# A change to a kernel

A Trainium2 kernel in Tile. Each change is traced through the code before it is run; then its result is given, and at the end why.

## The inputs

From the reference program:

~~~python
D_MODEL = 1024
BATCH = 1
SEQ = 2048
DEPTH = 1
HEAD_DIM = 64
ATT_GROUPS = ((128, 1), (512, 4), (2048, 16))
HEADS_PER_GROUP = 4
N_ATT_HEADS = HEADS_PER_GROUP * len(ATT_GROUPS)
ATT_WIDTH = N_ATT_HEADS * HEAD_DIM
ATT_MERGED = HEADS_PER_GROUP * HEAD_DIM
BLK = 128
POOL_WINDOWS = (2, 4, 8, 16)
POOL_GROUP_WIDTH = 3 * D_MODEL // 16
POOL_WIDTH = POOL_GROUP_WIDTH * len(POOL_WINDOWS)
D_FF = 4 * D_MODEL
N_IN = 3 * ATT_WIDTH + POOL_WIDTH + 2 * D_MODEL
NORM_EPS = 1e-6
ALIBI_MAX_BIAS = 8.0
kernel_name = "hybrid_dilated_attn_pool_gated_block"
_drawn_inputs = setup_inputs
def setup_inputs(seed: int = 0) -> dict:
    key = jax.random.key(seed)
    ks = jax.random.split(key, 12)
    f32 = jnp.float32
    def nrm(k, shape, fan_in):
        return jax.random.normal(k, shape, f32) * (fan_in ** -0.5)
    def gain(k, shape):
        return 1.0 + 0.02 * jax.random.normal(k, shape, f32)
    return {
        "x": jax.random.normal(ks[0], (BATCH, SEQ, D_MODEL), f32),
        "norm_mix_g": gain(ks[1], (DEPTH, D_MODEL)),
        "w_in": nrm(ks[2], (DEPTH, D_MODEL, N_IN), D_MODEL),
        "w_att_out": nrm(ks[3], (DEPTH, ATT_MERGED, D_MODEL), ATT_MERGED),
        "w_pool_grp": nrm(ks[4], (DEPTH, len(POOL_WINDOWS), POOL_GROUP_WIDTH, POOL_GROUP_WIDTH),
                          POOL_GROUP_WIDTH),
        "pool_scale": 1.0 + 0.1 * jax.random.normal(ks[5], (DEPTH, POOL_WIDTH), f32),
        "w_pool_out": nrm(ks[6], (DEPTH, POOL_WIDTH, D_MODEL), POOL_WIDTH),
        "w_out": nrm(ks[7], (DEPTH, D_MODEL, D_MODEL), D_MODEL),
        "norm_mlp_g": gain(ks[8], (DEPTH, D_MODEL)),
        "w_mlp_in": nrm(ks[9], (DEPTH, D_MODEL, D_FF), D_MODEL),
        "w_mlp_out": nrm(ks[10], (DEPTH, D_FF, D_MODEL), D_FF),
        "norm_final_g": gain(ks[11], (D_MODEL,)),
    }
def setup_inputs(seed=0):
    import zlib
    import numpy as np
    out = dict(_drawn_inputs(seed))
    spreads = {}
    factors = {'norm_mix_g': 4.755, 'norm_mlp_g': 9.392, 'norm_final_g': 8.002}
    for name, (base, spread) in spreads.items():
        noise = np.random.default_rng([zlib.crc32(name.encode()), seed]).standard_normal(out[name].shape)
        drawn = base * np.exp(spread * noise) if base else spread * noise
        out[name] = __import__('jax').numpy.asarray(drawn.astype(out[name].dtype))
    for name, factor in factors.items():
        out[name] = (out[name] * factor).astype(out[name].dtype)
    return out
~~~

## The kernel

This version passes the check below. Parts that the changes do not touch are left out, as marked.

~~~python
import math
from contextlib import ExitStack
import concourse.bass as bass
import concourse.tile as tile
from concourse import mybir
from concourse.masks import make_identity
from concourse._compat import with_exitstack
F32 = mybir.dt.float32
F32R = mybir.dt.float32r
AF = mybir.ActivationFunctionType
ALU = mybir.AluOpType
AX = mybir.AxisListType
PSUM = bass.MemoryType.PSUM
DRAM = bass.MemoryType.DRAM
P = 128
D = 1024
KD = D // P
SEQ = 2048
C = 512
NCH = SEQ // C
DFF = 4096
HD = 64
HPG = 4
NHEADS = 12
POOL_W = 768
EPS = 1e-6
MASKED = -1.0e30
SLOPES = [2.0 ** (-8.0 * (i + 1) / NHEADS) for i in range(NHEADS)]
DIL = (1, 4, 16)
POOL_SEGS = (
# ... lines 31 to 36 left out
)
H0 = 16
@with_exitstack
def trunk_kernel(ctx: ExitStack, tc, xt, w_qk, w_v, w_pz, w_grp, w_gates, w_att, w_pool, w_o, w_1, w_2, cols, out):
    nc = tc.nc
    const = ctx.enter_context(tc.tile_pool(name="const", bufs=1))
    dram = ctx.enter_context(tc.tile_pool(name="dram", bufs=1, space=DRAM))
    w_pzg_d = dram.tile([POOL_W // P, P, KD * P], F32, name="w_pzg_d")
    v_d = [dram.tile([SEQ, HPG * HD], F32, name=f"v_d{g}") for g in (1, 2)]
    o2_d = dram.tile([P, 2, SEQ], F32, name="o2_d")
    wts_d = dram.tile([NCH, 3, HPG, C], F32, name="wts_d")
    a_d = dram.tile([NCH, P, 2, C], F32, name="a_d")
    p_d = dram.tile([NCH, 6, P, C], F32, name="p_d")
    h_d = dram.tile([KD, P, SEQ], F32, name="h_d")
    ident = const.tile([P, P], F32, name="ident")
    make_identity(nc, ident)
    ones = const.tile([P, P], F32, name="ones")
    nc.vector.memset(ones, 1.0)
    colt = const.tile([P, 3 * KD + POOL_W // P], F32, name="colt")
    nc.sync.dma_start(colt, cols)
    g_mix, g_mlp, g_fin = colt[:, 0:KD], colt[:, KD:2 * KD], colt[:, 2 * KD:3 * KD]
    pscale = colt[:, 3 * KD:]
    steps = const.tile([P, 2 * P], F32, name="steps")
    nc.gpsimd.iota(steps, pattern=[[1, 2 * P]], base=-P, channel_multiplier=-1,
                   allow_small_or_imprecise_dtypes=True)
    nc.gpsimd.affine_select(steps, steps, pattern=[[-1, 2 * P]], compare_op=ALU.is_ge, fill=MASKED,
                            base=P, channel_multiplier=1)
    nc.gpsimd.affine_select(steps, steps, pattern=[[1, 2 * P]], compare_op=ALU.is_ge, fill=MASKED,
                            base=0, channel_multiplier=-1)
    inv_cnt = const.tile([P, 6, H0], F32, name="inv_cnt")
    nc.gpsimd.iota(inv_cnt, pattern=[[0, 6], [1, H0]], base=1, channel_multiplier=0,
                   allow_small_or_imprecise_dtypes=True)
    for i, segs in enumerate(POOL_SEGS):
        for p0, p1, w in segs:
            nc.vector.tensor_scalar_min(inv_cnt[p0:p1, i, :], inv_cnt[p0:p1, i, :], float(w))
    nc.vector.reciprocal(inv_cnt, inv_cnt)
    rstd = const.tile([P, SEQ], F32, name="rstd")
    rstd_col = const.tile([P, SEQ // P], F32, name="rstd_col")
    eps = const.tile([P, 1], F32, name="eps")
    nc.vector.memset(eps, EPS)
    negm2 = const.tile([P, 16 * HPG], F32, name="negm2")
    l2 = const.tile([P, 16 * HPG], F32, name="l2")
    io = ctx.enter_context(tc.tile_pool(name="io", bufs=1, reuse_waits="tile"))
    def pool_of(stack, name, **kw):
        return stack.enter_context(tc.tile_pool(name=name, bufs=1, reuse_waits="tile", **kw))
    def split_load(src, n, key, pool=None, tag="w", bufs=4, lo_on=None):
        raw = io.tile([P, n], F32, name=f"raw_{key}", tag="raw", bufs=3)
        nc.sync.dma_start(raw, src)
        hi = (pool or io).tile([P, n], F32R, name=f"hi_{key}", tag=tag + "hi", bufs=bufs)
        lo = (pool or io).tile([P, n], F32R, name=f"lo_{key}", tag=tag + "lo", bufs=bufs)
        nc.scalar.copy(hi, raw)
        (lo_on or nc.vector).tensor_sub(lo, raw, hi.bitcast(F32))
        return hi, lo
    def mm3(ps, terms):
        n = len(terms)
        for i, (lh, ll, rh, rl) in enumerate(terms):
            nc.tensor.matmul(ps, lh, rh, start=(i == 0), stop=False)
            nc.tensor.matmul(ps, lh, rl, start=False, stop=False)
            nc.tensor.matmul(ps, ll, rh, start=False, stop=(i == n - 1))
    def mm3_chunk(ps, w, u):
        (wh, wl), (uh, ul) = w, u
        mm3(ps, [(wh[:, k * P:(k + 1) * P], wl[:, k * P:(k + 1) * P], uh[k], ul[k]) for k in range(len(uh))])
    def ssq_to_rstd(pool, ps, ssq, dst, key, tags=("rs_v", "rs_y", "rs_t"), bufs=None):
        n = ssq.shape[-1]
        nc.tensor.matmul(ps, ones, ssq, start=True, stop=True)
        y = pool.tile([P, n], F32, name=f"y_{key}", tag=tags[0], bufs=bufs)
        nc.scalar.activation(y, ps, AF.Ln, scale=1.0 / D, bias=eps)
        nc.scalar.activation(y, y, AF.Exp, scale=-0.5)
        v = pool.tile([P, n], F32, name=f"var_{key}", tag=tags[1], bufs=bufs)
        nc.vector.tensor_scalar(v, ps, 1.0 / D, EPS, op0=ALU.mult, op1=ALU.add)
        t = pool.tile([P, n], F32, name=f"t_{key}", tag=tags[2], bufs=bufs)
        nc.vector.tensor_mul(t, y, y)
        nc.vector.tensor_mul(t, t, v)
        nc.vector.tensor_scalar(t, t, -0.5, 1.5, op0=ALU.mult, op1=ALU.add)
        nc.vector.tensor_mul(dst, y, t)
    def load_piece(src, key):
        t = io.tile([P, C], F32, name=f"x_{key}", tag="xk", bufs=4)
        nc.sync.dma_start(t, src)
        return t
    def load_x(c, k, key):
        return load_piece(xt[c, :, k, :], f"{key}_{k}")
    def normed(src, gain, rs, hi, lo, key, lo_on=None):
        u = io.tile([P, C], F32, name=f"u_{key}", tag="xu", bufs=2)
        nc.vector.scalar_tensor_tensor(u, src, gain, rs, op0=ALU.mult, op1=ALU.mult)
        nc.scalar.copy(hi, u)
        (lo_on or nc.vector).tensor_sub(lo, u, hi.bitcast(F32))
    xs = ExitStack()
    xpool = pool_of(xs, "xpool")
    def x_pair(key):
        return (xpool.tile([P, C], F32R, name=f"xh_{key}", tag="xh", bufs=9),
                xpool.tile([P, C], F32R, name=f"xl_{key}", tag="xl", bufs=8))
    def norm_x(c, key):
        his, los = [], []
        for k in range(KD):
            hi, lo = x_pair(f"{key}_{k}")
            normed(load_x(c, k, key), g_mix[:, k:k + 1], rstd[:, c * C:(c + 1) * C], hi, lo, f"{key}_{k}")
            his.append(hi)
            los.append(lo)
        return his, los
    def gained_x(c, key, ssq=None, pool=None):
        his, los = [], []
        for k in range(KD):
# ... lines 139 to 143 left out
            if ssq is not None:
                if k == 0:
                    nc.scalar.square(ssq, xk)
                else:
                    sq = pool.tile([P, C], F32, name=f"sq_{key}_{k}", tag="sq", bufs=2)
# ... lines 149 to 157 left out
    def ps_a1(key):
        return ps1.tile([P, C], F32, name=f"mm1_{key}", tag="mm1", bufs=8)
    folds = ExitStack()
    fold = pool_of(folds, "fold")
    for half in range(2):
        grp = fold.tile([96, 2, 2, 192], F32, name=f"grp{half}", tag="grp", bufs=2)
        nc.sync.dma_start(grp, w_grp[half])
        for quarter in range(4):
            wz = fold.tile([96, 2, 2, 256], F32, name=f"wz{half}_{quarter}", tag="wz", bufs=4)
            nc.sync.dma_start(wz, w_pz[half, quarter])
            for k in (2 * quarter, 2 * quarter + 1):
# ... lines 169 to 173 left out
                ev = fold.tile([P, 3, P], F32, name=f"pzg{half}_{k}", tag="pzg", bufs=6)
# ... lines 175 to 183 left out
    q2 = [g2pool.tile([P, 16, P], F32, name=f"q2_{hp}") for hp in range(2)]
    k2 = [g2pool.tile([P, 16, P], F32, name=f"k2_{hp}") for hp in range(2)]
    with ExitStack() as st:
        a1 = pool_of(st, "a1")
        wqk, wv = [], []
        for c in range(NCH):
            cs = slice(c * C, (c + 1) * C)
            ssq = a1.tile([P, C], F32, name=f"ssq{c}", tag="ssq", bufs=2)
# ... lines 192 to 221 left out
            for t in range(4):
                vt = a1.tile([P, 256], F32, name=f"v2n_{c}_{t}", tag="v2n", bufs=3)
# ... lines 224 to 231 left out
    def ps_mm(key):
        return psum.tile([P, C], F32, name=f"mm_{key}", tag="mm", bufs=3)
    def attn_block(g, q, ks, vs, negm, l, col, o_dst, key):
        nb = len(ks)
        W = nb * P
        st = steps[:, 2 * P - W:]
        ps_s = psum.tile([P, 2, C], F32, name=f"s_{key}", tag="s")
# ... lines 239 to 244 left out
        s = att.tile([P, HPG, 2 * P], F32, name=f"sb_{key}", tag="s", bufs=2)
# ... lines 246 to 253 left out
        ps_t = psum.tile([P, nb, C], F32, name=f"t_{key}", tag="t")
# ... lines 255 to 257 left out
        pt = att.tile([P, 2, C], F32, name=f"pt_{key}", tag="pt", bufs=2)
        nc.scalar.copy(pt[:, :nb], ps_t)
        ps_o = psum.tile([P, 2, P], F32, name=f"o_{key}", tag="o")
# ... lines 261 to 269 left out
    o2 = o2pool.tile([P, 2, SEQ], F32, name="o2")
    v2r = v_d[1].rearrange("(i r) c -> r i c", r=16)
    def attn_g2(r):
        v2 = o2pool.tile([P, 256], F32, name=f"v2_{r}", tag="v2", bufs=4)
        nc.sync.dma_start(v2, v2r[r])
        attn_block(2, [q2[hp][:, r, :] for hp in range(2)], [[k2[hp][:, r, :] for hp in range(2)]], [v2],
                   negm2, l2, r * HPG, o2.rearrange("p h (i r) -> p h r i", r=16)[:, :, r, :], f"g2_{r}")
    with ExitStack() as st:
        a2 = pool_of(st, "a2")
        zext = [a2.tile([P, H0 + C], F32, name=f"zext{n}") for n in range(6)]
        for n in range(6):
            nc.vector.memset(zext[n][:, :H0], 0.0)
        for c in range(NCH):
            u = gained_x(c, f"a2_{c}")
            for n in range(6):
# ... lines 285 to 294 left out
                pf = a2.tile([P, C], F32, name=f"pf_{c}_{n}", tag="pf", bufs=3)
# ... lines 296 to 298 left out
                while w < wmax:
                    rows = slice(min(p0 for p0, _, ww in POOL_SEGS[n] if ww > w), P)
                    s = a2.tile([P, H0 + C], F32, name=f"sum_{c}_{n}_{w}", tag="psum", bufs=2)
# ... lines 302 to 323 left out
    for c in range(NCH):
        u = xh, xl = norm_x(c, f"a3_{c}")
        ot, negm, ll = {}, {}, {}
        for g in (1, 0):
            qk = []
            for i in range(4):
# ... lines 330 to 332 left out
                t = a3p.tile([P, C], F32, name=f"qk_{c}_{g}_{i}", tag=f"q{g}" if i < 2 else f"k{g}",
# ... lines 334 to 342 left out
            for t in range(4):
# ... lines 344 to 347 left out
                vt = a3p.tile([P, 256], F32, name=f"v{g}n_{c}_{t}", tag=f"vn{g}", bufs=3 if g else 6)
# ... lines 349 to 353 left out
            if g:
                for r in range(4):
                    vt = a3p.tile([P, 256], F32, name=f"v1_{c}_{r}", tag="v1", bufs=9)
# ... lines 357 to 359 left out
            ot[g] = mg.tile([P, 2, C], F32, name=f"ot_{c}_{g}", tag=f"ot{g}", bufs=1)
            negm[g] = mg.tile([P, 4 * HPG], F32, name=f"negm_{c}_{g}", tag=f"negm{g}", bufs=2)
            ll[g] = mg.tile([P, 4 * HPG], F32, name=f"l_{c}_{g}", tag=f"l{g}", bufs=2)
# ... lines 363 to 381 left out
        nm = mg.tile([HPG, 3, C], F32, name=f"nm_{c}", tag="nm")
        lr = mg.tile([HPG, 3, C], F32, name=f"lr_{c}", tag="lr")
        for g in range(3):
            ps = psum.tile([HPG, 2, C], F32, name=f"row_{c}_{g}", tag="s")
# ... lines 386 to 399 left out
        mn = mg.tile([HPG, C], F32, name=f"mn_{c}", tag="mn")
# ... lines 401 to 410 left out
        o2c = mg.tile([P, 2, C], F32, name=f"o2c_{c}", tag="o2c")
        nc.sync.dma_start(o2c, o2_d[:, :, c * C:(c + 1) * C])
        af = mg.tile([P, 2, C], F32, name=f"af_{c}", tag="af")
        for g in range(3):
            for hp in range(2):
                wb = mg.tile([P, C], F32, name=f"wb_{c}_{g}_{hp}", tag="wb", bufs=3)
# ... lines 417 to 430 left out
    with ExitStack() as st:
        bp = pool_of(st, "b")
        psb = pool_of(st, "psb", space=PSUM)
        stats = []
        def b_stats():
            sc, sv = stats.pop()
            ssq_to_rstd(bp, ps_b(f"st{sc}"), sv, rstd[:, sc * C:(sc + 1) * C], f"h{sc}", ("sig", "mt", "sig"), 2)
        def ps_b(key):
            return psb.tile([P, C], F32, name=f"mmb_{key}", tag="mmb", bufs=8)
        def gate(c, br, e, u):
            w = split_load(w_gates[(1 - br) * KD + e], D, f"bg_{c}_{br}_{e}")
            ps = ps_b(f"bg_{c}_{br}_{e}")
            mm3_chunk(ps, w, u)
            return ps
        def pair(what, c, srcs):
            his, los = [], []
            for n, src in enumerate(srcs):
                t = load_piece(src, f"{what}_{c}_{n}")
                hi = bp.tile([P, C], F32R, name=f"{what}h_{c}_{n}", tag=what + "h", bufs=len(srcs))
                lo = bp.tile([P, C], F32R, name=f"{what}l_{c}_{n}", tag=what + "l", bufs=len(srcs))
                nc.scalar.copy(hi, t)
                nc.vector.tensor_sub(lo, t, hi.bitcast(F32))
                his.append(hi)
                los.append(lo)
            return his, los
        ahead = []
        for c in range(NCH):
# ... lines 458 to 466 left out
            for br in range(2):
                if br:
                    aa = pair("a", c, [a_d[c, :, hp] for hp in range(2)])
                for e in range(KD):
                    if e == 2 and stats:
                        b_stats()
                    ps = ahead.pop(0) if ahead else gate(c, br, e, u)
                    sig = bp.tile([P, C], F32, name=f"sig_{c}_{br}_{e}", tag="sig", bufs=2)
                    nc.scalar.activation(sig, ps, AF.Sigmoid)
                    ps2 = ps_b(f"bo_{c}_{br}_{e}")
                    if br == 0:
                        w = split_load(w_pool[e], POOL_W, f"bp_{c}_{e}")
                        mm3_chunk(ps2, w, pp)
                        m = bp.tile([P, C], F32, name=f"mf_{c}_{e}", tag="mf", bufs=KD)
                        nc.vector.tensor_mul(m, sig, ps2)
                        mf.append(m)
                    else:
# ... lines 484 to 488 left out
                        t = bp.tile([P, C], F32, name=f"mt_{c}_{e}", tag="mt", bufs=2)
                        nc.vector.tensor_mul(t, sig, ps2)
                        nc.vector.tensor_add(t, t, mf[e])
                        hi = bp.tile([P, C], F32R, name=f"mh_{c}_{e}", tag="mh", bufs=8)
                        lo = bp.tile([P, C], F32R, name=f"ml_{c}_{e}", tag="ml", bufs=8)
                        nc.scalar.copy(hi, t)
                        nc.vector.tensor_sub(lo, t, hi.bitcast(F32))
                        mh.append(hi)
                        ml.append(lo)
            if c < NCH - 1:
                ssq = bp.tile([P, C], F32, name=f"hss_{c}", tag="hss", bufs=1)
            else:
                ssq = io.tile([P, C], F32, name=f"hss_{c}", tag="xk", bufs=4)
            for e in range(KD):
                w = split_load(w_o[e], D, f"bw_{c}_{e}")
                h = bp.tile([P, C], F32, name=f"h_{c}_{e}", tag="h", bufs=3)
# ... lines 505 to 507 left out
                nc.vector.tensor_add(h, ps, h)
                nc.gpsimd.dma_start(h_d[e, :, c * C:(c + 1) * C], h)
                if e == 0:
                    nc.scalar.square(ssq, h)
                else:
                    sq = bp.tile([P, C], F32, name=f"hsq_{c}_{e}", tag="hsq", bufs=2)
                    nc.scalar.square(sq, h)
                    nc.vector.tensor_add(ssq, ssq, sq)
            stats.append((c, ssq))
    HT = SEQ // 2
    NT = HT // C
    NB = DFF // P // 2
    NF = 2
    with ExitStack() as st:
        cp = pool_of(st, "c")
        pc = pool_of(st, "psc", space=PSUM)
        def norm_half(hf):
            m = []
            for t in range(NT):
                his, los = [], []
                at = slice(hf * HT + t * C, hf * HT + (t + 1) * C)
                for k in range(KD):
                    key = f"m_{hf}_{t}_{k}"
                    if t == 0:
                        hi, lo = x_pair(key)
                    else:
                        hi = cp.tile([P, C], F32R, name=f"mh_{key}", tag="mh", bufs=KD)
                        lo = cp.tile([P, C], F32R, name=f"ml_{key}", tag="ml", bufs=KD)
                    hk = load_piece(h_d[k, :, at], f"hk_{key}")
                    normed(hk, g_mlp[:, k:k + 1], rstd[:, at], hi, lo, key, nc.gpsimd if k % 2 else None)
                    his.append(hi)
                    los.append(lo)
                m.append((his, los))
            return m
        def hidden(hf, b, m):
            fs = (2 * b, 2 * b + 1)
            w, hid = {}, {}
            order = [(f, t) for f in fs for t in range(NT)]
            if b == 0:
                order.sort(key=lambda ft: ft[1])
            for f, t in order:
                if f not in w:
                    w[f] = split_load(w_1[f], D, f"c1_{hf}_{f}")
                    hid[f] = (cp.tile([P, HT], F32R, name=f"hh_{hf}_{f}", tag="hh", bufs=4),
                              cp.tile([P, HT], F32R, name=f"hl_{hf}_{f}", tag="hl", bufs=4))
                hh, hl = hid[f]
                ts = slice(t * C, (t + 1) * C)
                ps = pc.tile([P, C], F32, name=f"z_{hf}_{f}_{t}", tag="z", bufs=4)
                mm3_chunk(ps, w[f], m[t])
                rl = cp.tile([P, C], F32, name=f"rl_{hf}_{f}_{t}", tag="rl", bufs=3)
                nc.scalar.activation(rl, ps, AF.Relu)
                nc.vector.tensor_mul(rl, rl, rl)
                nc.scalar.copy(hh[:, ts], rl)
                nc.vector.tensor_sub(hl[:, ts], rl, hh[:, ts].bitcast(F32))
            return [hid[f] for f in fs]
        def project(hf, b, hid, acc):
            t0 = hf * HT
            w2 = [split_load(w_2[f], D, f"c2_{hf}_{f}") for f in range(2 * b + 2 - len(hid), 2 * b + 2)]
            pieces = [(t * C, (t + 1) * C) for t in range(NT)]
            if len(hid) > 2:
                pieces = pieces[:-1] + [(HT - C, HT - C // 2), (HT - C // 2, HT)]
            for p0, p1 in pieces:
                ts = slice(p0, p1)
                key = f"{hf}_{b}_{p0}"
                ssq = None
                for e in range(KD):
                    es = slice(e * P, (e + 1) * P)
                    ps = pc.tile([P, C], F32, name=f"y_{key}_{e}", tag="y", bufs=4)[:, :p1 - p0]
                    mm3(ps, [(w[0][:, es], w[1][:, es], hh[:, ts], hl[:, ts]) for w, (hh, hl) in zip(w2, hid)])
                    if b == 0:
                        hk = load_piece(h_d[e, :, t0 + p0:t0 + p1], f"hr_{hf}_{p0}_{e}")
                        nc.vector.tensor_add(acc[e][:, ts], ps, hk)
                    else:
                        nc.vector.tensor_add(acc[e][:, ts], ps, acc[e][:, ts])
                    if b == NB - 1:
                        if e == 0:
                            ssq = cp.tile([P, C], F32, name=f"fss_{key}", tag="fss", bufs=2)[:, :p1 - p0]
                            nc.scalar.square(ssq, acc[e][:, ts])
                        else:
                            sq = cp.tile([P, C], F32, name=f"fsq_{key}_{e}", tag="rl", bufs=3)[:, :p1 - p0]
                            nc.scalar.square(sq, acc[e][:, ts])
                            (nc.gpsimd if hf and p1 < HT else nc.vector).tensor_add(ssq, ssq, sq)
                    if hf and e == 2 and finals:
                        final_rstd()
                if b == NB - 1:
                    finals.append((key, t0, p0, p1, ssq, acc))
                    if p1 == HT and hf:
                        final_rstd()
                    if len(scaled):
                        final_out()
        finals, scaled = [], []
        def final_rstd():
            key, t0, p0, p1, ssq, acc = finals.pop(0)
            n = p1 - p0
            rs = rstd[:, t0 + p0:t0 + p1]
            ps = pc.tile([P, C], F32, name=f"fst_{key}", tag="z", bufs=4)[:, :n]
            ssq_to_rstd(cp, ps, ssq, rs, f"f{key}", ("rl",) * 3, 3)
            if t0 and p1 < HT:
                warm = cp.tile([P, 1], F32, name=f"warm_{key}", tag="warm", bufs=1)
                nc.scalar.activation(warm, rs[:, 0:1], AF.Ln)
            scaled.append((key, t0, p0, p1, rs, acc))
        def final_out():
            key, t0, p0, p1, rs, acc = scaled.pop(0)
            n, ts = p1 - p0, slice(p0, p1)
            o, per = None, D // n if t0 else 1
            for e in range(KD):
                if e % per == 0:
                    o = (io.tile([P, D], F32, name=f"fo_{key}_{e}", tag="raw", bufs=3) if t0 else
                         cp.tile([P, C], F32, name=f"fo_{key}_{e}", tag="rl", bufs=3))
                oe = o[:, e % per * n:(e % per + 1) * n]
                if (e % 3 == 2) if p1 == HT and t0 else (e % 2 and not t0):
                    nc.scalar.mul(oe, acc[e][:, ts], g_fin[:, e:e + 1])
                    nc.gpsimd.tensor_mul(oe, oe, rs)
                else:
                    nc.vector.scalar_tensor_tensor(oe, acc[e][:, ts], g_fin[:, e:e + 1], rs,
                                                   op0=ALU.mult, op1=ALU.mult)
                if e % per == per - 1:
                    dst = out[(e + 1 - per) * P:(e + 1) * P, t0 + p0:t0 + p1].rearrange("(e p) t -> p e t", p=P)
                    nc.sync.dma_start(dst, o.rearrange("p (e t) -> p e t", e=per))
        steps_c = [(hf, b) for hf in range(2) for b in range(NB)]
        acc, m, pend = None, None, None
        for hf, b in steps_c + [(2, 0)]:
            nxt = None
            if hf < 2:
                if b == 0:
                    m = norm_half(hf)
                nxt = hidden(hf, b, m)
                if stats:
                    sc, sv = stats.pop()
                    ps = pc.tile([P, C], F32, name="st_last", tag="z", bufs=4)
                    ssq_to_rstd(cp, ps, sv, rstd[:, sc * C:(sc + 1) * C], f"h{sc}", ("rl",) * 3, 3)
            while finals:
                final_rstd()
                final_out()
            if pend is not None:
                phf, pb, hid = pend
                if (phf, pb) == (1, NB - 2):
                    pend = (hf, b, hid + nxt)
                    continue
                if pb == 0:
                    acc = [cp.tile([P, HT], F32, name=f"acc_{phf}_{e}", tag="acc", bufs=KD) for e in range(KD)]
                project(phf, pb, hid, acc)
            pend = (hf, b, nxt)
        while scaled:
            final_out()
    xs.close()
def kernel(x, norm_mix_g, w_in, w_att_out, w_pool_grp, pool_scale, w_pool_out, w_out, norm_mlp_g, w_mlp_in,
           w_mlp_out, norm_final_g):
    import numpy as np
    import concourse.bacc as bacc
    from concourse.bass_utils import run_bass_kernel_spmd
    def a(v):
        return np.asarray(v)
    def stat(w, nk=KD):
        n = w.shape[1] // P
        return np.ascontiguousarray(w.reshape(nk, P, n, P).transpose(2, 1, 0, 3).reshape(n, P, nk * P))
    x, w_in = a(x)[0], a(w_in)[0]
    xt = np.ascontiguousarray(x.reshape(NCH, C, KD, P).transpose(0, 3, 2, 1))
    qk = np.concatenate([w_in[:, o + g * 256:o + (g + 1) * 256] for g in range(3) for o in (0, 768)], axis=1)
    v = w_in[:, 1536:2304].reshape(2, 4, P, 3, 256).transpose(3, 0, 2, 1, 4).reshape(3, 2, P, D)
    pz = w_in[:, 2304:3072].T.reshape(2, 2, 2, 96, 4, 256).transpose(0, 4, 3, 1, 2, 5)
    grp = a(w_pool_grp)[0].reshape(2, 2, 2, 96, 192).transpose(0, 3, 1, 2, 4)
    watt = a(w_att_out)[0].reshape(2, P, 2, 4, P).transpose(2, 1, 3, 0, 4).reshape(2, P, D)
    cols = np.concatenate([a(g).reshape(-1, P).T for g in (norm_mix_g, norm_mlp_g, norm_final_g, pool_scale)], axis=1)
    ins = {
        "xt": xt, "w_qk": stat(qk), "w_v": v, "w_pz": pz, "w_grp": grp,
        "w_gates": stat(w_in[:, 3072:]), "w_att": watt, "w_pool": stat(a(w_pool_out)[0], 6),
        "w_o": stat(a(w_out)[0]), "w_1": stat(a(w_mlp_in)[0]), "w_2": a(w_mlp_out)[0].reshape(DFF // P, P, D),
        "cols": cols,
    }
    ins = {f"in_{n}": np.ascontiguousarray(t) for n, t in ins.items()}
    nc = bacc.Bacc("TRN2", target_bir_lowering=False, num_devices=1)
    args = [nc.dram_tensor(n, t.shape, mybir.dt.from_np(t.dtype), kind="ExternalInput").ap() for n, t in ins.items()]
    args.append(nc.dram_tensor("out_t", (D, SEQ), F32, kind="ExternalOutput").ap())
    with tile.TileContext(nc, schedule_with_timeline_sim=True) as tc:
        trunk_kernel(tc, *args)
    r = run_bass_kernel_spmd(nc, [ins], core_ids=[0])
    return np.ascontiguousarray(r.results[0]["out_t"].T)[None]
~~~

## The check

Each version is built for the chip and then run in the instruction-level simulator with its race detector on. The run must end, and the outputs must be finite and agree with the reference within bounds. A version can fail by a data race, a semaphore race, a deadlock, NaN or inf, wrong values, a read of memory that it has not written, or a refusal by the build. The simulator fills memory that was never written with NaN and refuses most reads of bytes that still belong to an earlier tile. Tile gives a tile its slot at its first write; tiles of one tag take their slots in the order in which the code first writes them, while other ready work may be reordered; a deadlock over slots is found when the kernel is built.

## Change 1, to the kernel above

~~~diff
--- before.py
+++ after.py
@@ -36,10 +36,14 @@
     ((0, 128, 16),),
 )
 H0 = 16
+NPR = DFF // P // 2
+HT = SEQ // 2
 @with_exitstack
 def trunk_kernel(ctx: ExitStack, tc, xt, w_qk, w_v, w_pz, w_grp, w_gates, w_att, w_pool, w_o, w_1, w_2, cols, out):
     nc = tc.nc
     const = ctx.enter_context(tc.tile_pool(name="const", bufs=1))
+    mixs = ExitStack()
+    mixc = mixs.enter_context(tc.tile_pool(name="mixc", bufs=1, reuse_waits="tile"))
     dram = ctx.enter_context(tc.tile_pool(name="dram", bufs=1, space=DRAM))
     w_pzg_d = dram.tile([POOL_W // P, P, KD * P], F32, name="w_pzg_d")
     v_d = [dram.tile([SEQ, HPG * HD], F32, name=f"v_d{g}") for g in (1, 2)]
@@ -48,7 +52,11 @@
     a_d = dram.tile([NCH, P, 2, C], F32, name="a_d")
     p_d = dram.tile([NCH, 6, P, C], F32, name="p_d")
     h_d = dram.tile([KD, P, SEQ], F32, name="h_d")
-    ident = const.tile([P, P], F32, name="ident")
+    hg_d = dram.tile([KD, P, SEQ], F32, name="hg_d")
+    hss_d = dram.tile([NCH, P, C], F32, name="hss_d")
+    hid_d = [[dram.tile([NPR, P, C], F32, name=f"hid_d{hf}_{i}") for i in range(5)] for hf in range(2)]
+    w2s_d = [dram.tile([NPR, P, C], F32, name=f"w2s_d{i}") for i in range(4)]
+    ident = mixc.tile([P, P], F32, name="ident")
     make_identity(nc, ident)
     ones = const.tile([P, P], F32, name="ones")
     nc.vector.memset(ones, 1.0)
@@ -56,27 +64,28 @@
     nc.sync.dma_start(colt, cols)
     g_mix, g_mlp, g_fin = colt[:, 0:KD], colt[:, KD:2 * KD], colt[:, 2 * KD:3 * KD]
     pscale = colt[:, 3 * KD:]
-    steps = const.tile([P, 2 * P], F32, name="steps")
+    steps = mixc.tile([P, 2 * P], F32, name="steps")
     nc.gpsimd.iota(steps, pattern=[[1, 2 * P]], base=-P, channel_multiplier=-1,
                    allow_small_or_imprecise_dtypes=True)
     nc.gpsimd.affine_select(steps, steps, pattern=[[-1, 2 * P]], compare_op=ALU.is_ge, fill=MASKED,
                             base=P, channel_multiplier=1)
     nc.gpsimd.affine_select(steps, steps, pattern=[[1, 2 * P]], compare_op=ALU.is_ge, fill=MASKED,
                             base=0, channel_multiplier=-1)
-    inv_cnt = const.tile([P, 6, H0], F32, name="inv_cnt")
+    inv_cnt = mixc.tile([P, 6, H0], F32, name="inv_cnt")
     nc.gpsimd.iota(inv_cnt, pattern=[[0, 6], [1, H0]], base=1, channel_multiplier=0,
                    allow_small_or_imprecise_dtypes=True)
     for i, segs in enumerate(POOL_SEGS):
         for p0, p1, w in segs:
             nc.vector.tensor_scalar_min(inv_cnt[p0:p1, i, :], inv_cnt[p0:p1, i, :], float(w))
     nc.vector.reciprocal(inv_cnt, inv_cnt)
-    rstd = const.tile([P, SEQ], F32, name="rstd")
-    rstd_col = const.tile([P, SEQ // P], F32, name="rstd_col")
+    rstd = mixc.tile([P, SEQ], F32, name="rstd")
+    rstd_col = mixc.tile([P, SEQ // P], F32, name="rstd_col")
     eps = const.tile([P, 1], F32, name="eps")
     nc.vector.memset(eps, EPS)
-    negm2 = const.tile([P, 16 * HPG], F32, name="negm2")
-    l2 = const.tile([P, 16 * HPG], F32, name="l2")
-    io = ctx.enter_context(tc.tile_pool(name="io", bufs=1, reuse_waits="tile"))
+    negm2 = mixc.tile([P, 16 * HPG], F32, name="negm2")
+    l2 = mixc.tile([P, 16 * HPG], F32, name="l2")
+    ios = ExitStack()
+    io = ios.enter_context(tc.tile_pool(name="io", bufs=1, reuse_waits="tile"))
     def pool_of(stack, name, **kw):
         return stack.enter_context(tc.tile_pool(name=name, bufs=1, reuse_waits="tile", **kw))
     def split_load(src, n, key, pool=None, tag="w", bufs=4, lo_on=None):
@@ -431,10 +440,6 @@
     with ExitStack() as st:
         bp = pool_of(st, "b")
         psb = pool_of(st, "psb", space=PSUM)
-        stats = []
-        def b_stats():
-            sc, sv = stats.pop()
-            ssq_to_rstd(bp, ps_b(f"st{sc}"), sv, rstd[:, sc * C:(sc + 1) * C], f"h{sc}", ("sig", "mt", "sig"), 2)
         def ps_b(key):
             return psb.tile([P, C], F32, name=f"mmb_{key}", tag="mmb", bufs=8)
         def gate(c, br, e, u):
@@ -468,8 +473,6 @@
                 if br:
                     aa = pair("a", c, [a_d[c, :, hp] for hp in range(2)])
                 for e in range(KD):
-                    if e == 2 and stats:
-                        b_stats()
                     ps = ahead.pop(0) if ahead else gate(c, br, e, u)
                     sig = bp.tile([P, C], F32, name=f"sig_{c}_{br}_{e}", tag="sig", bufs=2)
                     nc.scalar.activation(sig, ps, AF.Sigmoid)
@@ -495,10 +498,7 @@
                         nc.vector.tensor_sub(lo, t, hi.bitcast(F32))
                         mh.append(hi)
                         ml.append(lo)
-            if c < NCH - 1:
-                ssq = bp.tile([P, C], F32, name=f"hss_{c}", tag="hss", bufs=1)
-            else:
-                ssq = io.tile([P, C], F32, name=f"hss_{c}", tag="xk", bufs=4)
+            ssq = bp.tile([P, C], F32, name=f"hss_{c}", tag="hss", bufs=1)
             for e in range(KD):
                 w = split_load(w_o[e], D, f"bw_{c}_{e}")
                 h = bp.tile([P, C], F32, name=f"h_{c}_{e}", tag="h", bufs=3)
@@ -507,150 +507,237 @@
                 mm3_chunk(ps, w, (mh, ml))
                 nc.vector.tensor_add(h, ps, h)
                 nc.gpsimd.dma_start(h_d[e, :, c * C:(c + 1) * C], h)
+                hg = bp.tile([P, C], F32, name=f"hg_{c}_{e}", tag="hg", bufs=2)
+                nc.scalar.mul(hg, h, g_mlp[:, e:e + 1])
+                nc.gpsimd.dma_start(hg_d[e, :, c * C:(c + 1) * C], hg)
                 if e == 0:
                     nc.scalar.square(ssq, h)
                 else:
                     sq = bp.tile([P, C], F32, name=f"hsq_{c}_{e}", tag="hsq", bufs=2)
                     nc.scalar.square(sq, h)
                     nc.vector.tensor_add(ssq, ssq, sq)
-            stats.append((c, ssq))
-    HT = SEQ // 2
-    NT = HT // C
-    NB = DFF // P // 2
-    NF = 2
+            nc.gpsimd.dma_start(hss_d[c], ssq)
+    xs.close()
+    ios.close()
+    mixs.close()
+    def split(pool, src, key, tag, bufs):
+        hi = pool.tile([P, C], F32R, name=f"{tag}h_{key}", tag=tag + "h", bufs=bufs)
+        lo = pool.tile([P, C], F32R, name=f"{tag}l_{key}", tag=tag + "l", bufs=bufs)
+        nc.scalar.copy(hi, src)
+        nc.vector.tensor_sub(lo, src, hi.bitcast(F32))
+        return hi, lo
+    def mm_acc(ps, terms, start, stop):
+        n = len(terms)
+        for i, (lh, ll, rh, rl) in enumerate(terms):
+            nc.tensor.matmul(ps, lh, rh, start=start and i == 0, stop=False, skip_group_check=True)
+            nc.tensor.matmul(ps, lh, rl, start=False, stop=False, skip_group_check=True)
+            nc.tensor.matmul(ps, ll, rh, start=False, stop=stop and i == n - 1, skip_group_check=True)
+    cps = ExitStack()
+    pc = pool_of(cps, "psc", space=PSUM)
+    def ps_c(key):
+        return pc.tile([P, C], F32, name=f"z_{key}", tag="z", bufs=8)
+    KH = KD // 2
     with ExitStack() as st:
-        cp = pool_of(st, "c")
-        pc = pool_of(st, "psc", space=PSUM)
-        def norm_half(hf):
-            m = []
-            for t in range(NT):
-                his, los = [], []
-                at = slice(hf * HT + t * C, hf * HT + (t + 1) * C)
-                for k in range(KD):
-                    key = f"m_{hf}_{t}_{k}"
-                    if t == 0:
-                        hi, lo = x_pair(key)
+        cp = pool_of(st, "c1")
+        t1s, h22s, b21s = {}, {}, {}
+        def make(hf, name):
+            out = []
+            for kk in range(KH):
+                def piece(k, t, tag="hx", bufs=3):
+                    x = cp.tile([P, C], F32, name=f"{tag}_{hf}_{name}_{k}_{t}", tag=tag, bufs=bufs)
+                    nc.sync.dma_start(x, hg_d[k, :, hf * HT + t * C:hf * HT + (t + 1) * C])
+                    return x
+                if name == "B11":
+                    src = piece(kk, 0)
+                elif name == "T1":
+                    src = t1s[kk] = cp.tile([P, C], F32, name=f"tt_{hf}_{kk}", tag="tt", bufs=KH)
+                    a, b = piece(kk, 1), piece(kk, 0)
+                    nc.gpsimd.tensor_sub(src, a, b)
+                elif name == "T2":
+                    h22s[kk] = piece(kk + KH, 1, "h22", KH)
+                    src = t1s[kk]
+                    nc.gpsimd.tensor_sub(src, h22s[kk], src)
+                elif name == "B22":
+                    src = h22s[kk]
+                elif name == "T3":
+                    src = h22s[kk]
+                    nc.gpsimd.tensor_sub(src, src, piece(kk, 1))
+                elif name == "B21":
+                    src = b21s[kk] = piece(kk + KH, 0)
+                else:
+                    src = t1s[kk]
+                    nc.vector.tensor_sub(src, b21s[kk], src)
+                out.append(split(cp, src, f"{hf}_{kk}", "m" + name, KH))
+            return out
+        def w2_sums(j):
+            raw = []
+            for f in (2 * j, 2 * j + 1):
+                r = cp.tile([P, D], F32, name=f"r2_{f}", tag="raw", bufs=RAWB)
+                nc.sync.dma_start(r, w_2[f])
+                raw.append(r)
+            a11, a21, a12, a22 = (r[:, i * C:(i + 1) * C] for r in raw for i in range(2))
+            for i, s in enumerate(sums(a11, a12, a21, a22, f"2_{j}")):
+                nc.gpsimd.dma_start(w2s_d[i][j], s)
+        def sums(a11, a12, a21, a22, key):
+            s1, s2, s3, s4 = (cp.tile([P, C], F32, name=f"s{i}_{key}", tag="s", bufs=SB) for i in range(1, 5))
+            nc.gpsimd.tensor_add(s1, a21, a22)
+            nc.gpsimd.tensor_sub(s2, s1, a11)
+            nc.gpsimd.tensor_sub(s4, a12, s2)
+            nc.gpsimd.tensor_sub(s3, a11, a21)
+            return s1, s2, s3, s4
+        RAWB, SB, WB, ZB = 4, 5, 5, 12
+        ORDER1 = ("A11 B11 b", "S1 T1 c", "S2 T2 b", "S4 B22 c", "S3 T3 b", "A12 B21 a", "A22 T4 b")
+        MADE = ("B11", "T1", "T2", "B22", "T3", "B21", "T4")
+        for hf in range(2):
+            m = {}
+            for cpl in range(NPR // 2):
+                js = (2 * cpl, 2 * cpl + 1)
+                w, bank, mid = {}, {}, {}
+                for j in js:
+                    raw = []
+                    for f in (2 * j, 2 * j + 1):
+                        r = cp.tile([P, D], F32, name=f"r1_{hf}_{f}", tag="raw", bufs=RAWB)
+                        nc.sync.dma_start(r, w_1[f])
+                        raw.append(r)
+                    a11, a12, a21, a22 = (r[:, i * C:(i + 1) * C] for r in raw for i in range(2))
+                    s1, s2, s3, s4 = sums(a11, a12, a21, a22, f"1_{hf}_{j}")
+                    w[j] = {"A11": a11, "A12": a12, "A22": a22, "S1": s1, "S2": s2, "S3": s3, "S4": s4}
+                for n, step in enumerate(ORDER1):
+                    a, b, bk = step.split()
+                    if cpl == 0:
+                        for name in ((b,) if n else ("B11",)):
+                            m[name] = make(hf, name)
+                    for j in js:
+                        key = f"{hf}_{j}"
+                        wh, wl = split(cp, w[j][a], f"{key}_{a}", "w", WB)
+                        first = (j, bk) not in bank
+                        if first:
+                            bank[j, bk] = ps_c(f"{key}_{bk}")
+                        ps = bank[j, bk]
+                        mm_acc(ps, [(wh[:, k * P:(k + 1) * P], wl[:, k * P:(k + 1) * P], *m[b][k])
+                                    for k in range(KH)], first, True)
+                        def new(what):
+                            return cp.tile([P, C], F32, name=f"z{what}_{key}", tag="zz", bufs=ZB)
+                        def relu2(t):
+                            nc.vector.scalar_tensor_tensor(t, t, 0.0, t, op0=ALU.max, op1=ALU.mult)
+                        if n in (0, 1, 2):
+                            t = mid[j, a] = new(a)
+                            nc.scalar.copy(t, ps)
+                        elif n < 6:
+                            t = mid[j, {3: "S2", 4: "S1", 5: "A11"}[n]]
+                            nc.vector.tensor_add(t, ps, t)
+                            relu2(t)
+                        else:
+                            t = mid[j, "C21"] = new("c21")
+                            nc.scalar.activation(t, ps, AF.Relu)
+                            nc.scalar.square(t, t)
+                        put = lambda i, t: nc.gpsimd.dma_start(hid_d[hf][i][j], t)
+                        c11, c12, c22 = (mid.get((j, x)) for x in ("A11", "S2", "S1"))
+                        if n == 4:
+                            put(2, c22)
+                            t = new("t3")
+                            nc.gpsimd.tensor_sub(t, c22, c12)
+                            put(4, t)
+                        elif n == 5:
+                            put(0, c11)
+                            nc.gpsimd.tensor_sub(c12, c12, c11)
+                            put(3, c12)
+                        elif n == 6:
+                            put(1, t)
+                w2_sums(hf * (NPR // 2) + cpl)
+    with ExitStack() as st:
+        cp = pool_of(st, "c2")
+        ORDER2 = ("A11 B11 b", "A12 B21 a", "S2 T2 b", "S1 T1 c", "S3 T3 b", "S4 B22 c", "A22 T4 b")
+        LAST = 4
+        def weights(name, j, hf):
+            r = cp.tile([P, C], F32, name=f"r2_{hf}_{name}_{j}", tag="raw", bufs=4)
+            if name[0] == "A":
+                f, e = 2 * j + (name[2] == "2"), int(name[1]) - 1
+                nc.sync.dma_start(r, w_2[f, :, e * C:(e + 1) * C])
+            else:
+                nc.sync.dma_start(r, w2s_d[int(name[1]) - 1][j])
+            return split(cp, r, f"{hf}_{name}_{j}", "w", 3)
+        def finish(hf, t, ys, r2):
+            at = slice(hf * HT + t * C, hf * HT + (t + 1) * C)
+            key = f"{hf}_{t}"
+            ssq = cp.tile([P, C], F32, name=f"fss_{key}", tag="fss", bufs=2)
+            for e in range(KD):
+                last = hf and t == 0 and e >= KD // 2
+                on = nc.vector if last else nc.gpsimd
+                h = cp.tile([P, C], F32, name=f"hr_{key}_{e}", tag="hr", bufs=3)
+                nc.sync.dma_start(h, h_d[e, :, at])
+                on.tensor_mul(ys[e], ys[e], r2)
+                on.tensor_add(ys[e], ys[e], h)
+                if e == 0:
+                    nc.scalar.square(ssq, ys[e])
+                else:
+                    sq = cp.tile([P, C], F32, name=f"fsq_{key}_{e}", tag="fsq", bufs=2)
+                    nc.scalar.square(sq, ys[e])
+                    nc.vector.tensor_add(ssq, ssq, sq)
+            rs = cp.tile([P, C], F32, name=f"frs_{key}", tag="frs", bufs=1)
+            ssq_to_rstd(cp, ps_c(f"fst_{key}"), ssq, rs, f"f{key}", ("fsq", "fsq", "fsq"), 2)
+            for e in range(KD):
+                nc.vector.scalar_tensor_tensor(ys[e], ys[e], g_fin[:, e:e + 1], rs, op0=ALU.mult, op1=ALU.mult)
+                nc.sync.dma_start(out[e * P:(e + 1) * P, at], ys[e])
+        for hf in range(2):
+            r2s = []
+            for t in range(2):
+                s = cp.tile([P, C], F32, name=f"hss_{hf}_{t}", tag="fss", bufs=2)
+                nc.sync.dma_start(s, hss_d[2 * hf + t])
+                r2 = cp.tile([P, C], F32, name=f"r2_{hf}_{t}", tag="r2", bufs=3)
+                ssq_to_rstd(cp, ps_c(f"st_{hf}_{t}"), s, r2, f"h{hf}_{t}", ("fsq", "fsq", "fsq"), 2)
+                nc.vector.tensor_mul(r2, r2, r2)
+                r2s.append(r2)
+            bank, res, acc = {}, {}, {}
+            for n, step in enumerate(ORDER2):
+                a, b, bk = step.split()
+                first = n in (0, 1, 3)
+                if first:
+                    bank[bk] = [ps_c(f"{hf}_{n}_{e}") for e in range(4)]
+                ps = bank[bk]
+                def load(i, j, tag, bufs):
+                    x = cp.tile([P, C], F32, name=f"x_{hf}_{n}_{j}_{i}", tag=tag, bufs=bufs)
+                    nc.sync.dma_start(x, hid_d[hf][i][j])
+                    return x
+                def operands(j):
+                    w = weights(a, j, hf)
+                    if b == "B11":
+                        src = load(0, j, "xs", 4)
+                    elif b == "B21":
+                        src = res[b, j] = load(1, j, "res", 3 * NPR)
+                    elif b == "T2":
+                        res["T1", j] = load(3, j, "res", 3 * NPR)
+                        res["B22", j] = load(2, j, "res", 3 * NPR)
+                        src = cp.tile([P, C], F32, name=f"t2_{hf}_{j}", tag="t2", bufs=3)
+                        nc.vector.tensor_sub(src, res["B22", j], res["T1", j])
+                        nc.gpsimd.tensor_sub(res["B21", j], res["B21", j], src)
+                    elif b == "T3":
+                        src = load(4, j, "xs", 4)
                     else:
-                        hi = cp.tile([P, C], F32R, name=f"mh_{key}", tag="mh", bufs=KD)
-                        lo = cp.tile([P, C], F32R, name=f"ml_{key}", tag="ml", bufs=KD)
-                    hk = load_piece(h_d[k, :, at], f"hk_{key}")
-                    normed(hk, g_mlp[:, k:k + 1], rstd[:, at], hi, lo, key, nc.gpsimd if k % 2 else None)
-                    his.append(hi)
-                    los.append(lo)
-                m.append((his, los))
-            return m
-        def hidden(hf, b, m):
-            fs = (2 * b, 2 * b + 1)
-            w, hid = {}, {}
-            order = [(f, t) for f in fs for t in range(NT)]
-            if b == 0:
-                order.sort(key=lambda ft: ft[1])
-            for f, t in order:
-                if f not in w:
-                    w[f] = split_load(w_1[f], D, f"c1_{hf}_{f}")
-                    hid[f] = (cp.tile([P, HT], F32R, name=f"hh_{hf}_{f}", tag="hh", bufs=4),
-                              cp.tile([P, HT], F32R, name=f"hl_{hf}_{f}", tag="hl", bufs=4))
-                hh, hl = hid[f]
-                ts = slice(t * C, (t + 1) * C)
-                ps = pc.tile([P, C], F32, name=f"z_{hf}_{f}_{t}", tag="z", bufs=4)
-                mm3_chunk(ps, w[f], m[t])
-                rl = cp.tile([P, C], F32, name=f"rl_{hf}_{f}_{t}", tag="rl", bufs=3)
-                nc.scalar.activation(rl, ps, AF.Relu)
-                nc.vector.tensor_mul(rl, rl, rl)
-                nc.scalar.copy(hh[:, ts], rl)
-                nc.vector.tensor_sub(hl[:, ts], rl, hh[:, ts].bitcast(F32))
-            return [hid[f] for f in fs]
-        def project(hf, b, hid, acc):
-            t0 = hf * HT
-            w2 = [split_load(w_2[f], D, f"c2_{hf}_{f}") for f in range(2 * b + 2 - len(hid), 2 * b + 2)]
-            pieces = [(t * C, (t + 1) * C) for t in range(NT)]
-            if len(hid) > 2:
-                pieces = pieces[:-1] + [(HT - C, HT - C // 2), (HT - C // 2, HT)]
-            for p0, p1 in pieces:
-                ts = slice(p0, p1)
-                key = f"{hf}_{b}_{p0}"
-                ssq = None
-                for e in range(KD):
+                        src = res["B21" if b == "T4" else b, j]
+                    return w, split(cp, src, f"{hf}_{b}_{j}", "x", 3)
+                def step_mm(e, j, ops):
+                    (wh, wl), (xh, xl) = ops
                     es = slice(e * P, (e + 1) * P)
-                    ps = pc.tile([P, C], F32, name=f"y_{key}_{e}", tag="y", bufs=4)[:, :p1 - p0]
-                    mm3(ps, [(w[0][:, es], w[1][:, es], hh[:, ts], hl[:, ts]) for w, (hh, hl) in zip(w2, hid)])
-                    if b == 0:
-                        hk = load_piece(h_d[e, :, t0 + p0:t0 + p1], f"hr_{hf}_{p0}_{e}")
-                        nc.vector.tensor_add(acc[e][:, ts], ps, hk)
+                    mm_acc(ps[e], [(wh[:, es], wl[:, es], xh, xl)], first and j == 0, j == NPR - 1)
+                for j in range(NPR):
+                    ops = operands(j)
+                    for e in range(4):
+                        step_mm(e, j, ops)
+                for e in range(4):
+                    if n in (0, 2, 3):
+                        acc[n, e] = t = cp.tile([P, C], F32, name=f"y_{hf}_{n}_{e}", tag="acc", bufs=16)
+                        nc.scalar.copy(t, ps[e])
+                    elif n < 6:
+                        t = acc[{1: 0, 4: 3, 5: 2}[n], e]
+                        nc.vector.tensor_add(t, ps[e], t)
                     else:
-                        nc.vector.tensor_add(acc[e][:, ts], ps, acc[e][:, ts])
-                    if b == NB - 1:
-                        if e == 0:
-                            ssq = cp.tile([P, C], F32, name=f"fss_{key}", tag="fss", bufs=2)[:, :p1 - p0]
-                            nc.scalar.square(ssq, acc[e][:, ts])
-                        else:
-                            sq = cp.tile([P, C], F32, name=f"fsq_{key}_{e}", tag="rl", bufs=3)[:, :p1 - p0]
-                            nc.scalar.square(sq, acc[e][:, ts])
-                            (nc.gpsimd if hf and p1 < HT else nc.vector).tensor_add(ssq, ssq, sq)
-                    if hf and e == 2 and finals:
-                        final_rstd()
-                if b == NB - 1:
-                    finals.append((key, t0, p0, p1, ssq, acc))
-                    if p1 == HT and hf:
-                        final_rstd()
-                    if len(scaled):
-                        final_out()
-        finals, scaled = [], []
-        def final_rstd():
-            key, t0, p0, p1, ssq, acc = finals.pop(0)
-            n = p1 - p0
-            rs = rstd[:, t0 + p0:t0 + p1]
-            ps = pc.tile([P, C], F32, name=f"fst_{key}", tag="z", bufs=4)[:, :n]
-            ssq_to_rstd(cp, ps, ssq, rs, f"f{key}", ("rl",) * 3, 3)
-            if t0 and p1 < HT:
-                warm = cp.tile([P, 1], F32, name=f"warm_{key}", tag="warm", bufs=1)
-                nc.scalar.activation(warm, rs[:, 0:1], AF.Ln)
-            scaled.append((key, t0, p0, p1, rs, acc))
-        def final_out():
-            key, t0, p0, p1, rs, acc = scaled.pop(0)
-            n, ts = p1 - p0, slice(p0, p1)
-            o, per = None, D // n if t0 else 1
-            for e in range(KD):
-                if e % per == 0:
-                    o = (io.tile([P, D], F32, name=f"fo_{key}_{e}", tag="raw", bufs=3) if t0 else
-                         cp.tile([P, C], F32, name=f"fo_{key}_{e}", tag="rl", bufs=3))
-                oe = o[:, e % per * n:(e % per + 1) * n]
-                if (e % 3 == 2) if p1 == HT and t0 else (e % 2 and not t0):
-                    nc.scalar.mul(oe, acc[e][:, ts], g_fin[:, e:e + 1])
-                    nc.gpsimd.tensor_mul(oe, oe, rs)
-                else:
-                    nc.vector.scalar_tensor_tensor(oe, acc[e][:, ts], g_fin[:, e:e + 1], rs,
-                                                   op0=ALU.mult, op1=ALU.mult)
-                if e % per == per - 1:
-                    dst = out[(e + 1 - per) * P:(e + 1) * P, t0 + p0:t0 + p1].rearrange("(e p) t -> p e t", p=P)
-                    nc.sync.dma_start(dst, o.rearrange("p (e t) -> p e t", e=per))
-        steps_c = [(hf, b) for hf in range(2) for b in range(NB)]
-        acc, m, pend = None, None, None
-        for hf, b in steps_c + [(2, 0)]:
-            nxt = None
-            if hf < 2:
-                if b == 0:
-                    m = norm_half(hf)
-                nxt = hidden(hf, b, m)
-                if stats:
-                    sc, sv = stats.pop()
-                    ps = pc.tile([P, C], F32, name="st_last", tag="z", bufs=4)
-                    ssq_to_rstd(cp, ps, sv, rstd[:, sc * C:(sc + 1) * C], f"h{sc}", ("rl",) * 3, 3)
-            while finals:
-                final_rstd()
-                final_out()
-            if pend is not None:
-                phf, pb, hid = pend
-                if (phf, pb) == (1, NB - 2):
-                    pend = (hf, b, hid + nxt)
-                    continue
-                if pb == 0:
-                    acc = [cp.tile([P, HT], F32, name=f"acc_{phf}_{e}", tag="acc", bufs=KD) for e in range(KD)]
-                project(phf, pb, hid, acc)
-            pend = (hf, b, nxt)
-        while scaled:
-            final_out()
-    xs.close()
+                        acc[n, e] = t = cp.tile([P, C], F32, name=f"y_{hf}_{n}_{e}", tag="acc", bufs=16)
+                        nc.vector.tensor_copy(t, ps[e])
+                if n == 5:
+                    finish(hf, 1, [acc[2, e] for e in range(4)] + [acc[3, e] for e in range(4)], r2s[1])
+            finish(hf, 0, [acc[0, e] for e in range(4)] + [acc[6, e] for e in range(4)], r2s[0])
+    cps.close()
 def kernel(x, norm_mix_g, w_in, w_att_out, w_pool_grp, pool_scale, w_pool_out, w_out, norm_mlp_g, w_mlp_in,
            w_mlp_out, norm_final_g):
     import numpy as np
~~~

### Trace

1. The diff in order.
   - New constants `NPR` = 4096/128/2 = 16 and `HT` = 1024.
   - `ident`, `steps`, `inv_cnt`, `rstd`, `rstd_col`, `negm2` and `l2` move from `const` to a closable pool `mixc`; `io` becomes closable.
   - New DRAM tiles `hg_d`, `hss_d`, `hid_d`, `w2s_d`.
   - Part b loses `b_stats`; it gains tag `hg` (2 bufs) and stores to `hg_d` and `hss_d`; `hss` always comes from `bp`.
   - `xs`, `ios` and `mixs` close before the MLP.
   - MLP layer 1 (pool `c1`) is rewritten as a seven-product scheme: tags `hx`, `tt`, `h22`, `m*`, `raw`, `s`, `w`, `zz`, PSUM tag `z` (8).
   - Layer 2 (pool `c2`): tags `raw`, `w`, `x`, `res`, `xs`, `t2`, `acc`, `hr`, `fss`, `fsq`, `frs`, `r2`, and `ssq_to_rstd` called with new tags.

2. Are the moved names used after their pools close? After `mixs.close()` the code reads `ones`, `colt` (as `g_fin`) and `eps`, all still in `const`. `rstd`, `load_piece` and `split_load` are not called again. SBUF pools close in the order xpool, io, mixc, the reverse of opening. Nothing dangling.

3. Is the layer 1 algebra right? `w_1[2j]` gives `a11`, `a12` (k halves) and `w_1[2j+1]` gives `a21`, `a22`. S1=A21+A22, S2=S1-A11, S3=A11-A21, S4=A12-S2.
   - Bank b at n=0 holds P1. At n=2 it holds U2=P1+S2·T2, at n=4 U3=U2+S3·T3, and at n=6 U3+A22·T4 with T4=B21-T2, which is C21.
   - Bank c holds P5, then P5+S4·B22. At n=3 `mid["S2"]` becomes U2+P5+S4·B22 = C12, at n=4 `mid["S1"]` becomes P5+U3 = C22, and at n=5 `mid["A11"]` becomes P1+P2 = C11.
   
   All four match the seven-product identities.

4. Does leaving the token scale out of the hidden layer hold? relu(r·z)² = r²·relu(z)², and `nc.vector.tensor_mul(r2, r2, r2)` gives r², applied in `finish` by `on.tensor_mul(ys[e], ys[e], r2)`. The residual `h_d` is added afterwards, so the values agree.

5. PSUM accumulation: `start=first and i == 0` appears once per bank tile, and later steps use `start=False`. The Trainium skill's PSUM page says such a matmul adds where the bit is set, and that engine reads leave the bits alone. One tile of 512 fp32 fills one bank, so no neighbour clears its bits. The reads between steps, such as `nc.scalar.copy(t, ps)`, are tracked accesses of the same tile.

6. Slots in layer 1, couple 0.
   - `s` has 5 slots against 8 tiles: j=0 takes 4, j=1's s1 takes the fifth, and j=1's s2 waits for a release. s1 of j=0 is read by s2, then by its split at n=1, which needs only `w` slots (third of 5). It frees, so this is no cycle.
   - `hx` has 3 slots, and B21 keeps 4 pieces for T4. Piece 3 waits for piece 0, whose last reader is `nc.vector.tensor_sub(src, b21s[kk], src)`. That writes in place into `t1s[0]`, whose T2 split is over, and needs no new slot. Ready work may be reordered, so this too resolves.
   - `zz`: 10 tiles per couple in 12 slots. `raw`: four held until n=5/6, then the `w_2` pair follows.

7. Space of `c1`, near the limit, in KiB: hx 6, tt 8, h22 8, m 7·2·4·2 = 112, raw 16, s 10, w 20, zz 24, total 204 = 208,896 bytes. `const` adds 512+120+4, with padding under 700 bytes, so under 209,600. The usable figure is about 208 KiB, so it fits. `c2`: raw 8, w 12, x 12, hr 6, fss 4, fsq 4, frs 2, r2 6, xs 8, res 96, t2 6, acc 32 = 196, also fits. Part b gains 4 KiB from `hg`; some of its lines are left out, so its total cannot be formed.

8. Layer 2 products. n=0 P1, n=1 P2 added to `acc[0]` (C11), n=2 U2 in `acc[2]`, n=3 P5 in `acc[3]`, n=4 U3 added to `acc[3]` (C22), n=5 P5+P3 added to `acc[2]` (C12), n=6 C21. `hid_d` indices 0..4 hold B11, B21, B22, T1, T3, as the `put` calls store them, and the loads use the same numbers. The 12 bank tiles share 8 slots; the four of a free at n=1's add, before c starts at n=3. Sound.

9. `ssq_to_rstd` is first called in layer 2 for hf=0, t=0: `ssq_to_rstd(cp, ps_c(f"st_{hf}_{t}"), s, r2, f"h{hf}_{t}", ("fsq", "fsq", "fsq"), 2)`. Do three tiles of one tag fit in two slots?
   - y: first written by the `AF.Ln` activation, takes slot 0 of `fsq`.
   - v: first written by `nc.vector.tensor_scalar(v, ps, ...)`, takes slot 1.
   - t: first written by `nc.vector.tensor_mul(t, y, y)`, needs a third slot.
   
   Who could free one? The last reader of v is `nc.vector.tensor_mul(t, t, v)`, which needs t. The last reader of y is `nc.vector.tensor_mul(dst, y, t)`, which also needs t. So t waits for a release that can only come after t has been written.

10. Could another order escape this? Tiles of one tag get slots in the code's writing order, so y and v precede t on every schedule. Reordering other work frees neither, since both last readers depend on t. The pool's `bufs=1` is overridden by the call's `bufs=2`, so the count is two.
   Two other call shapes show the difference. The removed part b call used `("sig", "mt", "sig")` with 2, so y and t took two `sig` slots and v sat in `mt`; the removed MLP call used `("rl",) * 3` with 3. The new call has three tiles live at once and two slots. The call in `finish` repeats this.

11. Other places, briefly. `res` holds 48 tiles in 48 slots, and the second half's B21 waits on the first half's releases. `acc` holds 16 of 16 and `r2` has three slots, the fourth tile taking the one freed by `finish(hf, 1, ...)`. The GpSimd operands in `finish`, `make` and `sums` are all SBUF, and the DMAs of the new code touch only SBUF and DRAM.

12. Weighing. The algebra, PSUM flags, space of the printed pools and most slot counts close. The `fsq` cycle is certain on every schedule and lies over slots, which the build meets while allocating, before any simulated value exists. Forecast: the build reports a deadlock at the first `ssq_to_rstd` of layer 2.

Verdict before the run: it deadlocks (chance of passing: 3 in 100).

### Result

The version deadlocked.

~~~text
DeadlockException: Deadlock detected!
Tile t_h0_0_17902 (needed by I-17903, InstTensorTensor from kernel.py::117) is waiting for a slot of tag 'fsq' of pool 'c2' (bufs=2); all of that tag's slots are held by var_h0_0_17900, y_h0_0_17897.
Tile hr_0_1_3_20312 (needed by I-20313, InstDMACopy from kernel.py::668) is waiting for a slot of tag 'hr' of pool 'c2' (bufs=3); all of that tag's slots are held by hr_0_1_0_20293, hr_0_1_1_20298, hr_0_1_2_20305.
Tile x_1_1_0_1_21258 (needed by I-21259, InstDMACopy from kernel.py::700) is waiting for a slot of tag 'res' of pool 'c2' (bufs=48); all of that tag's slots are held by x_0_1_0_1_18330, x_0_1_10_1_18570, x_0_1_11_1_18594, x_0_1_12_1_18618, x_0_1_13_1_18642, x_0_1_14_1_18666, x_0_1_15_1_18690, x_0_1_1_1_18354, x_0_1_2_1_18378, x_0_1_3_1_18402, x_0_1_4_1_18426, x_0_1_5_1_18450, x_0_1_6_1_18474, x_0_1_7_1_18498, x_0_1_8_1_18522, x_0_1_9_1_18546, x_0_2_0_2_18720, x_0_2_0_3_18718, x_0_2_10_2_19010, x_0_2_10_3_19008, x_0_2_11_2_19039, x_0_2_11_3_19037, x_0_2_12_2_19068, x_0_2_12_3_19066, x_0_2_13_2_ [cut]
Tile t2_0_3_18809 (needed by I-18810, InstTensorTensor from kernel.py::712) is waiting for a slot of tag 't2' of pool 'c2' (bufs=3); all of that tag's slots are held by t2_0_0_18722, t2_0_1_18751, t2_0_2_18780.
Tile x_0_4_4_4_19650 (needed by I-19651, InstDMACopy from kernel.py::700) is waiting for a slot of tag 'xs' of pool 'c2' (bufs=4); all of that tag's slots are held by x_0_4_0_4_19554, x_0_4_1_4_19578, x_0_4_2_4_19602, x_0_4_3_4_19626.
Tile wh_0_A12_3_18398 (needed by I-18400, InstTensorCopy from kernel.py::526) is waiting for a slot of tag 'wh' of pool 'c2' (bufs=3); all of that tag's slots are held by wh_0_A12_0_18326, wh_0_A12_1_18350, wh_0_A12_2_18374.
Tile xh_0_B21_3_18404 (needed by I-18406, InstTensorCopy from kernel.py::526) is waiting for a slot of tag 'xh' of pool 'c2' (bufs=3); all of that tag's slots are held by xh_0_B21_0_18332, xh_0_B21_1_18356, xh_0_B21_2_18380.
[cut]
~~~

## Trying a fix

Step 9 found it: `t_h0_0` waits for a slot of `fsq` (bufs=2) held by `var_h0_0` and `y_h0_0`, whose last readers need `t`. The tag needs three slots at both `ssq_to_rstd` calls, and at the `sq` tile of `finish` that shares it.

~~~diff
--- before.py
+++ after.py
@@ -672,9 +672,9 @@
                     nc.scalar.square(ssq, ys[e])
                 else:
-                    sq = cp.tile([P, C], F32, name=f"fsq_{key}_{e}", tag="fsq", bufs=2)
+                    sq = cp.tile([P, C], F32, name=f"fsq_{key}_{e}", tag="fsq", bufs=3)
                     nc.scalar.square(sq, ys[e])
                     nc.vector.tensor_add(ssq, ssq, sq)
             rs = cp.tile([P, C], F32, name=f"frs_{key}", tag="frs", bufs=1)
-            ssq_to_rstd(cp, ps_c(f"fst_{key}"), ssq, rs, f"f{key}", ("fsq", "fsq", "fsq"), 2)
+            ssq_to_rstd(cp, ps_c(f"fst_{key}"), ssq, rs, f"f{key}", ("fsq", "fsq", "fsq"), 3)
             for e in range(KD):
                 nc.vector.scalar_tensor_tensor(ys[e], ys[e], g_fin[:, e:e + 1], rs, op0=ALU.mult, op1=ALU.mult)
@@ -686,5 +686,5 @@
                 nc.sync.dma_start(s, hss_d[2 * hf + t])
                 r2 = cp.tile([P, C], F32, name=f"r2_{hf}_{t}", tag="r2", bufs=3)
-                ssq_to_rstd(cp, ps_c(f"st_{hf}_{t}"), s, r2, f"h{hf}_{t}", ("fsq", "fsq", "fsq"), 2)
+                ssq_to_rstd(cp, ps_c(f"st_{hf}_{t}"), s, r2, f"h{hf}_{t}", ("fsq", "fsq", "fsq"), 3)
                 nc.vector.tensor_mul(r2, r2, r2)
                 r2s.append(r2)
~~~

With three slots `y`, `var` and `t` can all be live, and each call ends by releasing them. Pool `c2` grows by 2 KiB, from 196 to 198 KiB, under the usable 208 KiB with `const`. The waits on `hr`, `res`, `t2`, `xs`, `wh` and `xh` have releases that no longer hang on the cycle. The remaining risk is a fault in the simulated run, such as the accuracy of the seven products, which the deadlock would have hidden. Chance of passing: 88 in 100.

The patched version passed the check.

The run confirms that three `fsq` slots cure the fault for the check, and that no second fault hid behind it; the patched version was not run on a chip. The cost is 2 KiB of pool `c2`, and nothing of the change is given up. The three edits ran together, so the edit at the `finish` call is not proven alone. The printed code shows no further place to mend.

## Why change 1 failed

The rule follows from the message and the code: a tag needs as many slots as it has tiles alive together, and `ssq_to_rstd` keeps y, v and t alive at once. Before the change, each printed call gave them enough: in part b, v took a slot of `mt` while y and t took the two `sig` slots, and the MLP calls gave all three tiles three `rl` slots.

On a chip. The build stops while the instructions are being ordered, so no program exists and nothing reaches a chip.

The trace in hindsight. The forecast was right. Step 9 decided it and holds; step 10 rightly ruled out another order.

Recounted, 204 KiB for `c1` and 196 KiB for `c2` hold.

The patched version differs from the failing one only in `fsq`, so its pass settles in the simulator the doubts weighed in steps 3 to 8 and 11: the algebra, the flags, the `hx`, `s` and `res` slots, and the space, with `c2` now at 198 KiB. Step 7 left the total of part b unformed because lines are left out; the pass settles that as well.

To carry over. When a call to a shared helper gets new tags or a new `bufs`, count the tiles the helper keeps alive together under each tag, and check whether the last readers of the slot holders need the tile that is waiting.
